# Early-level pieces pipeline: split prefetch of f and q, four steps per piece, new pacing of the interleaved generator and a later GATES

A Trainium2 kernel in Tile, reviewed for correctness before it was run.

## The reference

~~~python
import jax, jax.numpy as jnp
from jax import lax
import numpy as np
D_MODEL = 1024
BATCH = 1
SEQ = 128
DEPTH = 1
DEC_BATCH = 1
DEC_SEQ = 1024
PAST_LEN = 128
GRID_W = 64
N_HEADS_A = 8
HEAD_K = 128
HEAD_V = 128
D_A = N_HEADS_A * HEAD_V
N_GROUPS_B = 4
GROUP_B = 128
D_B = N_GROUPS_B * GROUP_B
CHUNK = 32
EPS = 1e-6
SPLITS = (D_A, 2 * D_A, 3 * D_A, 4 * D_A, 5 * D_A, 5 * D_A + D_B, 5 * D_A + 2 * D_B,
          5 * D_A + 2 * D_B + D_MODEL)
D_IN = 5 * D_A + 2 * D_B + 2 * D_MODEL
kernel_name = "hgrn2_fnet_gated_diffusion_step"
def rms_norm(x, w):
    xf = x.astype(jnp.float32)
    y = xf * lax.rsqrt(jnp.mean(xf * xf, axis=-1, keepdims=True) + EPS)
    return (y * w.astype(jnp.float32)).astype(x.dtype)
def layer_lower_bounds(lb_raw):
    p = jax.nn.softmax(lb_raw.astype(jnp.float32), axis=0)
    cs = jnp.cumsum(p, axis=0)
    return cs - cs[0:1]
def grid_pos_embed(length, d):
    rows = length // GRID_W
    r = jnp.repeat(jnp.arange(rows, dtype=jnp.float32), GRID_W)
    col = jnp.tile(jnp.arange(GRID_W, dtype=jnp.float32), rows)
    nf = d // 4
    freqs = 1.0 / (10000.0 ** (jnp.arange(nf, dtype=jnp.float32) / nf))
    def emb(p):
        a = p[:, None] * freqs[None, :]
        return jnp.concatenate([jnp.sin(a), jnp.cos(a)], axis=-1)
    return jnp.concatenate([emb(r), emb(col)], axis=-1)
def hgrn2_chunk_scan(q, log_f, k, v, s0):
    B, L, H, _ = q.shape
    n = L // CHUNK
    def to_chunks(t):
        return t.reshape(B, n, CHUNK, H, t.shape[-1]).transpose(1, 0, 3, 2, 4)
    qc, gc, kc, vc = to_chunks(q), to_chunks(log_f), to_chunks(k), to_chunks(v)
    mask = jnp.tril(jnp.ones((CHUNK, CHUNK), dtype=bool))[:, :, None]
    def step(S, inp):
        qi, gi, ki, vi = inp
        b = jnp.cumsum(gi, axis=-2)
        diff = b[..., :, None, :] - b[..., None, :, :]
        decay = jnp.exp(jnp.where(mask, diff, -jnp.inf))
        att = jnp.einsum('bhtc,bhsc,bhtsc->bhts', qi, ki, decay)
        o = (jnp.einsum('bhts,bhsv->bhtv', att, vi)
             + jnp.einsum('bhtc,bhcv->bhtv', qi * jnp.exp(b), S))
        b_last = b[..., -1:, :]
        S_new = (jnp.exp(b_last[..., 0, :])[..., None] * S
                 + jnp.einsum('bhsc,bhsv->bhcv', ki * jnp.exp(b_last - b), vi))
        return S_new, o
    S_fin, o = lax.scan(step, s0, (qc, gc, kc, vc))
    o = o.transpose(1, 0, 3, 2, 4).reshape(B, L, H, -1)
    return o, S_fin
def forget_gate(fpre, lb):
    lbh = lb.reshape(N_HEADS_A, HEAD_K)
    log_f = jnp.logaddexp(jnp.log(lbh), jnp.log1p(-lbh) + jax.nn.log_sigmoid(fpre))
    return log_f, 1.0 - jnp.exp(log_f)
def mixer(h, lb_f, lb_b, w_in, gnorm_w, w_pa, w_pb, w_o, s0_f, s0_b):
    B, L, _ = h.shape
    proj = h @ w_in
    q, ff, fb, vi, zA, u, zB, gA, gB = jnp.split(proj, SPLITS, axis=-1)
    def heads(t):
        return t.reshape(B, L, N_HEADS_A, -1).astype(jnp.float32)
    qh = jax.nn.silu(heads(q))
    vh = heads(vi)
    logf_f, k_f = forget_gate(heads(ff), lb_f)
    logf_b, k_b = forget_gate(heads(fb), lb_b)
    o_f, S_f = hgrn2_chunk_scan(qh, logf_f, k_f, vh, s0_f.astype(jnp.float32))
    o_b_rev, S_b = hgrn2_chunk_scan(qh[:, ::-1], logf_b[:, ::-1], k_b[:, ::-1], vh[:, ::-1],
                                    s0_b.astype(jnp.float32))
    o = o_f + o_b_rev[:, ::-1]
    o = o * lax.rsqrt(jnp.mean(o * o, axis=-1, keepdims=True) + EPS)
    o = o * gnorm_w.astype(jnp.float32).reshape(N_HEADS_A, HEAD_V)
    yA = (o.reshape(B, L, D_A) * jax.nn.silu(zA.astype(jnp.float32))).astype(h.dtype)
    ug = u.astype(jnp.float32).reshape(B, L, N_GROUPS_B, GROUP_B)
    yF = jnp.fft.fft2(ug, axes=(1, 3), norm='ortho').real.reshape(B, L, D_B)
    yB = (yF * jax.nn.silu(zB.astype(jnp.float32))).astype(h.dtype)
    merged = jax.nn.sigmoid(gA) * (yA @ w_pa) + jax.nn.sigmoid(gB) * (yB @ w_pb)
    return merged @ w_o, S_f, S_b
def setup_inputs(seed: int = 0) -> dict:
    key = jax.random.key(seed)
    ks = jax.random.split(key, 16)
    D = D_MODEL
    f32 = jnp.float32
    return {
        "x_prompt": jax.random.normal(ks[0], (BATCH, SEQ, D), f32),
        "x_sample": jax.random.normal(ks[1], (DEC_BATCH, DEC_SEQ, D), f32),
        "state_hgrn": 0.3 * jax.random.normal(ks[2], (DEC_BATCH, DEPTH, 2, N_HEADS_A, HEAD_K, HEAD_V), f32),
        "c": jax.random.normal(ks[3], (DEC_BATCH, D), f32),
        "c_ctx": jax.random.normal(ks[4], (D,), f32),
        "norm_w": 1.0 + 0.01 * jax.random.normal(ks[5], (DEPTH, D), f32),
        "w_ada": 0.5 * D ** -0.5 * jax.random.normal(ks[6], (DEPTH, D, 3 * D), f32),
        "b_ada": 0.02 * jax.random.normal(ks[7], (DEPTH, 3 * D), f32),
        "w_in": D ** -0.5 * jax.random.normal(ks[8], (DEPTH, D, D_IN), f32),
        "lb_raw": 0.5 * jax.random.normal(ks[9], (DEPTH, 2, D_A), f32),
        "gnorm_w": 1.0 + 0.01 * jax.random.normal(ks[10], (DEPTH, D_A), f32),
        "w_pa": D_A ** -0.5 * jax.random.normal(ks[11], (DEPTH, D_A, D), f32),
        "w_pb": D_B ** -0.5 * jax.random.normal(ks[12], (DEPTH, D_B, D), f32),
        "w_o": D ** -0.5 * jax.random.normal(ks[13], (DEPTH, D, D), f32),
        "final_norm_w": 1.0 + 0.01 * jax.random.normal(ks[14], (D,), f32),
    }
def reference(x_prompt, x_sample, state_hgrn, c, c_ctx, norm_w, w_ada, b_ada, w_in, lb_raw,
              gnorm_w, w_pa, w_pb, w_o, final_norm_w):
    D = D_MODEL
    lbs = layer_lower_bounds(lb_raw)
    xp = x_prompt
    xs = x_sample + grid_pos_embed(x_sample.shape[1], D).astype(x_sample.dtype)[None]
    Bp = xp.shape[0]
    zero_state = jnp.zeros((Bp, N_HEADS_A, HEAD_K, HEAD_V), jnp.float32)
    ctx_states = []
    for l in range(DEPTH):
        mod_p = jax.nn.silu(c_ctx) @ w_ada[l] + b_ada[l]
        sh_p, sc_p, gt_p = mod_p[:D], mod_p[D:2 * D], mod_p[2 * D:]
        hp = rms_norm(xp, norm_w[l]) * (1.0 + sc_p) + sh_p
        out_p, sf, sb = mixer(hp, lbs[l, 0], lbs[l, 1], w_in[l], gnorm_w[l], w_pa[l], w_pb[l],
                              w_o[l], zero_state, zero_state)
        xp = xp + gt_p * out_p
        ctx_states.append(jnp.stack([sf, sb], axis=1).astype(x_prompt.dtype))
        mod_s = jax.nn.silu(c) @ w_ada[l] + b_ada[l]
        sh_s, sc_s, gt_s = mod_s[:, None, :D], mod_s[:, None, D:2 * D], mod_s[:, None, 2 * D:]
        hs = rms_norm(xs, norm_w[l]) * (1.0 + sc_s) + sh_s
        out_s, _, _ = mixer(hs, lbs[l, 0], lbs[l, 1], w_in[l], gnorm_w[l], w_pa[l], w_pb[l],
                            w_o[l], state_hgrn[:, l, 0], state_hgrn[:, l, 1])
        xs = xs + gt_s * out_s
    y_prompt = rms_norm(xp, final_norm_w)
    y_sample = rms_norm(xs, final_norm_w)
    new_state = jnp.stack(ctx_states, axis=1)
    return (y_prompt, y_sample, new_state)
_drawn_inputs = setup_inputs
def setup_inputs(seed=0):
    import zlib
    import numpy as np
    out = dict(_drawn_inputs(seed))
    spreads = {}
    factors = {'state_hgrn': 200.0, 'norm_w': 16.872, 'gnorm_w': 200.0, 'final_norm_w': 179.858}
    for name, (base, spread) in spreads.items():
        noise = np.random.default_rng([zlib.crc32(name.encode()), seed]).standard_normal(out[name].shape)
        drawn = base * np.exp(spread * noise) if base else spread * noise
        out[name] = __import__('jax').numpy.asarray(drawn.astype(out[name].dtype))
    for name, factor in factors.items():
        out[name] = (out[name] * factor).astype(out[name].dtype)
    return out
~~~

## The kernel before

This version passed the check below.

Parts that the change does not touch are left out, as marked.

~~~python
from contextlib import ExitStack, contextmanager
from itertools import chain, cycle
import numpy as np
import concourse.bass as bass
import concourse.tile as tile
from concourse import mybir
from concourse._compat import with_exitstack
from concourse.masks import make_identity
F32 = mybir.dt.float32
F32R = mybir.dt.float32r
I32 = mybir.dt.int32
AF = mybir.ActivationFunctionType
ALU = mybir.AluOpType
PSUM = bass.MemoryType.PSUM
P = 128
D = 1024
KT = D // P
LC = 128
LS = 1024
T = LC + LS
NCH = T // P
TW = 384
NT = T // TW
NH = 8
NG = 4
DEPTH = 1
GRID_W = 64
ROWS = LS // GRID_W
EPS = 1e-6
LEVELS = (1, 2, 4, 8, 16)
LATE_V = (2, 3)
LATER = 60
AHEAD = 4
STEP = 6
LATE_GT = -10
POOL_ADD = (4, 4, 5)
DVE_MUL = ()
DVE_LO = (6,)
DVE_W = ()
DVE_2 = (4, 7)
SUMS = (0, 0, 0)
WARM2 = (0, 0, 0, 0, 1, 0)
WARM = (0, 0, 2, 1, 2, 2)
STARTUP = "X0 X1 X2 A0 E0 A1 A2 A3 S0 S1 M0 H0 J0 W0 Q0 R0 S2 M1 J1 I0 W1 H1 Q1 T0 R1 M2 H2 J2 W2 Q2 I1 R2 T1 M3 J3 I2 W3 H3 Q3 R3 T2 M4 H4 J4 I3 Q4 R4 T3 M5 H5 J5 I4 Q5 R5 T4 M6 H6 I5 J6 Q6 R6 T5 M7 H7 J7 Q7 I6 R7 T6 I7 T7"
PRODUCTS = (1, 5, 6, 2, 7, 4, 3)
EARLY = (1, 2, 4)
GATES = 4
LATE = (8, 16)
GRAN = 8
PIECES = ((0, 640), (640, T))
PATTERN = (['VEVVEVVEVVEVV', 'VEVLVVLEVVLVVLEVVLVVLELFLF'] + 6 * ['EYLFYLEYLFLEFFFLEFLFLF'] +
           ['YLFYLFYLFLFFFLFLFLF', 'YFYFYFFF'])
HW = T // 2
W0 = 1280
FA = 2 * T // GRAN
SW = HW // 2
H1W = 640
def view(ap, off, dims):
    return bass.AP(ap.tensor, ap.offset + off, [list(ap.ap[0])] + [list(d) for d in dims])
@with_exitstack
def diffusion_step(ctx: ExitStack, tc: tile.TileContext, xT, x_tok, w_pr, w_v, w_ada, w_ada_gt,
                   w_pab, w_o, state, vecs, b_gt, fnorm, pos_c, pos_row_t, pos_col_t, masks_i, mask_d, chan_dft, ctx_dft,
                   seq_dft, sign_row, y, new_state):
    nc = tc.nc
    def pool(name, bufs, **kw):
        return tc.tile_pool(name=name, bufs=bufs, reuse_waits="tile", **kw)
    const = ctx.enter_context(pool("const", 1))
    dram = ctx.enter_context(tc.tile_pool(name="dram", bufs=1, space=bass.MemoryType.DRAM))
    banks = {}
    def open_psum(**bufs):
        stack = ExitStack()
        for tag, n in bufs.items():
# ... lines 73 to 75 left out
    v_dr = dram.tile([NH, P, NCH, P], F32, name="v_dr")
    ya_dr = dram.tile([NH, P, T], F32, name="ya_dr")
    yb_dr = dram.tile([NG, P, T], F32, name="yb_dr")
    q_dr = dram.tile([NH, P, T], F32, name="q_dr")
    kk_dr = dram.tile([NH, P, 2, T], F32, name="kk_dr")
    qq_dr = dram.tile([NH, P, 2, T], F32, name="qq_dr")
    fa_dr = dram.tile([NH, P, 2 * T // GRAN + NCH * 32], F32, name="fa_dr")
    f_dr = dram.tile([NH, P, 2, T], F32, name="f_dr")
    gz_dr = dram.tile([NH, P, T], F32, name="gz_dr")
    u_dr = dram.tile([NG, P, T], F32, name="u_dr")
    yf_dr = dram.tile([NG, P, T], F32, name="yf_dr")
    pa_dr = dram.tile([KT, P, T], F32, name="pa_dr")
    pb_dr = dram.tile([KT, P, T], F32, name="pb_dr")
    gt_dr = dram.tile([2, D], F32, name="gt_dr")
    g_dr = dram.tile([2, KT, P, T], F32, name="g_dr")
    @contextmanager
    def later(n):
        p = tc.cur_priority
        tc.cur_priority = p + n
        yield
        tc.cur_priority = p + 1
    def dense_ps():
        return banks["d"].tile([P, 512], F32, tag="d", name="d_ps")
    def scan_ps(tag="s"):
        return banks[tag].tile([P, 512], F32, tag=tag, name=tag + "_ps")
    ident = const.tile([P, P], F32, name="ident")
    make_identity(nc, ident)
    ones = const.tile([P, P], F32, name="ones")
    nc.vector.memset(ones, 1.0)
    eps = const.tile([P, 1], F32, name="eps")
    nc.vector.memset(eps, EPS)
    small = const.tile([P, 64], F32, name="small")
# ... lines 108 to 110 left out
    pos = const.tile([P, 2 + 4 * (ROWS + GRID_W)], F32, name="pos")
# ... lines 112 to 115 left out
    m_i = const.tile([P, len(LEVELS), 32], I32, name="m_i")
    m_d = const.tile([P, 32], F32, name="m_d")
    lb = const.tile([P, 16], F32, name="lb")
    omlb = const.tile([P, 16], F32, name="omlb")
    lbw = const.tile([P, 4, 16], F32, name="lbw")
# ... lines 121 to 128 left out
    sc = const.tile([P, KT, 2], F32, name="sc")
    nc.scalar.activation(sc, cv, AF.Sigmoid)
    nc.vector.tensor_tensor(out=sc, in0=sc, in1=cv, op=ALU.mult)
    b1 = const.tile([P, 8], F32, name="b1")
    nc.vector.tensor_scalar(out=b1, in0=b_col[:, 8:16], scalar1=1.0, scalar2=None, op0=ALU.add)
    std0 = const.tile([P, 1], F32, name="std0")
# ... lines 135 to 142 left out
    h1 = [[(ha if k < 4 else hb).tile([P, H1W], F32R, name=f"h1{p}{k}") for p in "hl"] for k in range(KT)]
    h2 = [[(b12 if k < 4 else hb).tile([P, HW], F32R, name=f"h2{p}{k}") for p in "hl"] for k in range(KT)]
# ... lines 145 to 147 left out
    def load_w(src, n_kt, width, pool, raws=1, eng=nc.gpsimd, sfx="", bufs=None):
        raw = pool.tile([P, n_kt, width], F32, tag="wr", name="w_raw", bufs=raws)
        nc.sync.dma_start(raw, src)
        return split_w(raw, n_kt, width, pool, eng, sfx, bufs)
    def split_w(raw, n_kt, width, pool, eng=nc.gpsimd, sfx="", bufs=None):
        hi = pool.tile([P, n_kt, width], F32R, tag="wh" + sfx, name="w_hi", bufs=bufs)
        nc.scalar.copy(hi, raw)
        lo = pool.tile([P, n_kt, width], F32R, tag="wl" + sfx, name="w_lo", bufs=bufs)
        eng.tensor_tensor(out=lo, in0=raw, in1=hi.bitcast(F32), op=ALU.subtract)
        return hi, lo
    last_pe = []
    def queued(ins):
        if last_pe:
            tc.add_manual_dep(ins.ins, last_pe.pop().name,
# ... lines 162 to 168 left out
    def mm3(out, pairs, mm=nc.tensor.matmul, first=True, last=True, **kw):
        n = len(pairs)
        for i, (sh, sl_, mh, ml) in enumerate(pairs):
            mm(out, lhsT=sh, rhs=mh, start=first and i == 0, stop=False, **kw)
            mm(out, lhsT=sh, rhs=ml, start=False, stop=False, **kw)
            mm(out, lhsT=sl_, rhs=mh, start=False, stop=last and i == n - 1, **kw)
    with pool("st", 1, side="right") as st, pool("st2", 2, side="right") as st2:
        sc32 = st.tile([P, KT, 32], F32, name="sc32")
# ... lines 177 to 182 left out
        xs = [st.tile([P, KT, TW], F32, name=f"xs{t}") for t in range(NT)]
        rstd = st.tile([P, T], F32, name="rstd")
        WAB = 4
        last_ada = []
        def load_ada(k):
            wa = st2.tile([P, KT, 2 * P], F32, tag="wa", name="wa", bufs=WAB)
            last_ada.append(nc.sync.dma_start(wa, w_ada[k]))
            return wa
        def statistics(t):
# ... lines 192 to 194 left out
            if mode == 0:
                ssum = st2.tile([P, TW], F32, name="ssum")
            for half in range(2):
# ... lines 198 to 205 left out
                if half:
                    sq = vb.tile([P, KT, 2 * P], F32, tag=("wh", "wl", "wh")[t], name="sq2").rearrange("p k n -> p (k n)")
                    sq = sq[:, :4 * TW].rearrange("p (k t) -> p k t", t=TW)
                else:
                    sq = st2.tile([P, 4, TW], F32, name="sq", bufs=1)
# ... lines 211 to 227 left out
            rs = st2.tile([P, 3], F32, name="rs")
# ... lines 229 to 238 left out
            dg = st2.tile([P, 3, P], F32, name="dg", bufs=1)
# ... lines 240 to 242 left out
            nc.tensor.matmul(rb, lhsT=ones, rhs=dg, start=True, stop=True)
            nc.scalar.copy(rstd[:, t * TW:(t + 1) * TW], rb)
        def modulation(k, wa):
            mod = scan_ps()
            gemv(mod, wa, 2 * P)
            md = st2.tile([P, 2 * P], F32, name="md", bufs=1)
            nc.scalar.copy(md, mod[:, :2 * P])
            mc = mod[:, 2 * P:]
            for i in range(2):
                nc.tensor.matmul(mc[:, 2 * i:2 * i + 2], lhsT=md[:, i * P:(i + 1) * P], rhs=sl[:, 0:2], start=True, stop=True)
            ab = st.tile([P, 4], F32, tag=f"ab{k}", name="ab")
# ... lines 254 to 263 left out
        def normalise(k, t, ab):
            o = t * TW
            xk = xs[t][:, k, :]
            if t == 2 and k not in DVE_2:
                hi, lo = h_at(k, o, T)
                (nc.vector if k in DVE_MUL else nc.gpsimd).tensor_tensor(out=xk, in0=xk, in1=rstd[:, o:], op=ALU.mult)
                nc.scalar.activation(xk, xk, AF.Identity, bias=ab[:, 3:4], scale=ab[:, 1:2])
                nc.scalar.copy(hi, xk)
                (nc.vector if k in DVE_LO else nc.gpsimd).tensor_tensor(out=lo, in0=xk, in1=hi.bitcast(F32), op=ALU.subtract)
                return
# ... lines 274 to 283 left out
        def gate0(k, a, b):
            for i in range(2):
# ... lines 286 to 290 left out
                if k == KT - 1:
                    n = -(-(b - a) // SW)
                    w = (b - a) // n
                    for p in range(n):
                        go = va.tile([P, SW], F32, tag="vo", name="go", bufs=2)[:, :w]
# ... lines 296 to 298 left out
        e_raw = vb.tile([P, KT, 2 * P], F32, tag="wr", name="w_raw")
        e_hi, e_lo = (va.tile([P, KT, 2 * P], F32R, tag="w" + x, name="e_" + x) for x in "hl")
        was, abs_ = [], []
        for what in STARTUP.split():
# ... lines 303 to 315 left out
            elif step == "W":
                ks = slice(2 * k, 2 * k + 2)
                nc.scalar.copy(e_hi[:, ks], e_raw[:, ks])
                (nc.vector if k in DVE_W else nc.gpsimd).tensor_tensor(out=e_lo[:, ks], in0=e_raw[:, ks], in1=e_hi[:, ks].bitcast(F32), op=ALU.subtract)
            elif step in "HJI":
# ... lines 321 to 325 left out
        with later(LATER):
            for n in range(4):
                wa = st2.tile([P, KT, 2 * P], F32, tag="wa", name="wa", bufs=4)
                nc.sync.dma_start(wa, w_ada_gt[n])
                bg = st2.tile([P, TW], F32, tag="ssum", name="bg")[0:2, :2 * P]
# ... lines 331 to 333 left out
                md = st2.tile([P, 2 * P], F32, name="md", bufs=1)
                nc.scalar.copy(md, mod[:, :2 * P])
                mr = mod[0:2, 2 * P:]
                nc.tensor.matmul(mr, lhsT=sl[:, 0:2], rhs=md, start=True, stop=True)
                nc.vector.tensor_tensor(out=bg, in0=bg, in1=mr, op=ALU.add)
                nc.sync.dma_start(gt_dr[:, n * 2 * P:(n + 1) * 2 * P], bg)
    def project_v(pr, chunks):
        raw = vb.tile([P, KT, 2 * P], F32, tag="wr", name="w_raw")
        nc.sync.dma_start(raw, w_v[pr])
        hi, lo = split_w(raw, KT, 2 * P, (vb, va)[pr % 2])
        for c in chunks:
            ps = dense_ps()[:, :2 * P]
            mm3(ps, [(*h_at(k, c * P, (c + 1) * P), hi[:, k, :], lo[:, k, :]) for k in range(KT)])
            vo = va.tile([P, SW], F32, tag="vo", name="vo", bufs=2)[:, :2 * P].rearrange("p (h v) -> p h v", h=2)
# ... lines 348 to 350 left out
    for w in (0, 3, 2, 1):
        tp = tstack.enter_context(pool(f"tp{w}", 1, side="right"))
        tm[w] = [[tp.tile([P, HW], F32R, name=f"t{w}{p}{k}") for p in "hl"] for k in range(4)]
    with pool("tg", 1, side="right") as tg:
        for pr in range(NH // 2):
            with tc.issue_after(last_ada[-1].ins):
                project_v(pr, range(5 if pr in LATE_V else 0, NCH))
            for k in ((0,1,2,3), (), (), ())[pr]:
                for j in range(2):
                    js = slice(j * SW, (j + 1) * SW)
                    r = tg.tile([P, 2, 2, SW], F32, name="r")
# ... lines 362 to 366 left out
                    ts = tg.tile([P, 4, SW], F32, name="ts")
                    for w, (x0, x1) in enumerate(((r[:, 0, 1], r[:, 0, 0]), (r[:, 1, 1], ts[:, 0]), (r[:, 1, 1], r[:, 0, 1]),
                                                  (r[:, 1, 0], ts[:, 1]))):
                        nc.vector.tensor_tensor(out=ts[:, w], in0=x0, in1=x1, op=ALU.subtract)
                        hi, lo = tm[w][k]
                        nc.scalar.copy(hi[:, js], ts[:, w])
                        nc.vector.tensor_tensor(out=lo[:, js], in0=ts[:, w], in1=hi[:, js].bitcast(F32), op=ALU.subtract)
    ph1.close()
# ... lines 375 to 381 left out
    def load_head(p, hd, tags=("kk", "qq", "fa")):
        kk, qq = (p.tile([P, 2, T], F32, tag=t, name=t) for t in tags[:2])
        nc.sync.dma_start(kk, kk_dr[hd])
        nc.sync.dma_start(qq, qq_dr[hd])
        fa = p.tile([P, FA + NCH * 32], F32, tag=tags[2], name="fa")
        nc.sync.dma_start(fa, fa_dr[hd])
        return kk, qq, fa[:, :FA], fa[:, FA:].rearrange("p (c t) -> p c t", t=32)
    def flat(x):
        return x.rearrange("p d t -> p (d t)")
    def grow(ff, kk, qq, m, w=T, g=1):
        n, mg, wg = w // (2 * m), m // g, w // g
        dims = [[2 * m, n], [w + m, 2], [1, m]]
        for x, off, step in ((qq, wg + mg, -(wg + mg)), (kk, mg, wg - mg)):
            xv = view(x, 0, dims)
            nc.vector.tensor_tensor(out=xv, in0=xv, in1=view(ff, off, [[2 * mg, n], [step, 2], [0, m]]), op=ALU.mult)
        fv = [view(ff, o, [[wg, 2], [2 * mg, n]]) for o in (0, mg)]
        nc.vector.tensor_tensor(out=fv[0], in0=fv[0], in1=fv[1], op=ALU.mult)
    def halves(x, km, m, w=T):
        nc.scalar.copy(km.rearrange("p (b i m) -> p b i m", i=2, m=m), view(x, 0, [[2 * m, w // (2 * m)], [w + m, 2], [1, m]]))
    def merge(a32, m, ps, n):
        pv = ps[:, :n * 32].rearrange("p (c t) -> p c t", t=32)
# ... lines 403 to 411 left out
    def fourier():
        cu = lp.tile([P, 2, W0], F32, tag="kk", name="cu")
# ... lines 414 to 421 left out
        for g in range(NG):
            nc.sync.dma_start(u, u_dr[g])
            wk = flat(lp.tile([P, 2, W0], F32, tag="qq", name="wk"))
# ... lines 425 to 429 left out
            nc.tensor.matmul(vc[:, :2 * P], lhsT=u[:, :LC], rhs=cd, start=True, stop=True)
            nc.scalar.copy(vcs, vc[:, :2 * P])
            yc = fps()
            for i in range(2):
                nc.tensor.matmul(yc[:, :P], lhsT=vcs[:, i, :], rhs=xd[:, i, :], start=i == 0, stop=i == 1)
            nc.scalar.copy(yf[:, :LC], yc[:, :P])
            ul = u[:, LC:]
            nc.gpsimd.tensor_tensor(out=pm[:, 0, 1:512], in0=ul[:, 1:512], in1=view(u, LC + 1023, [[-1, 511]]), op=ALU.add)
# ... lines 438 to 444 left out
            nc.vector.tensor_copy(fo[:, 3, 0:1], pm[:, 1, 256:257])
            yield
            for f in range(4):
                ps = fps()
                for i in range(2):
                    nc.tensor.matmul(ps[:, i * P:(i + 1) * P], lhsT=fo[:, f, i * P:(i + 1) * P], rhs=cd[:, f // 2, :],
                                     start=True, stop=True)
                nc.scalar.copy(fo[:, f], ps[:, :2 * P])
                if f % 2:
                    yield
            ps = fps()
            nc.tensor.matmul(ps[0:1, :P], lhsT=pm[:, 0, 256:257], rhs=cd[:, 0, :], start=True, stop=True)
            nc.scalar.copy(v256, ps[0:1, :P])
            vf = fo.rearrange("p f (i c) -> p f i c", i=2)
            os_ = pm[:, 1, :257]
            for odd in range(2):
                n = 256 if odd else 257
                for f in (2 + odd, odd):
                    tab = lp.tile([P, 2, 257], F32, name="tab")
                    nc.sync.dma_start(tab, seq_dft[:, f])
                    ps = fps()
                    for i in range(2):
                        nc.tensor.matmul(ps[:, :n], lhsT=vf[:, f, i, :], rhs=tab[:, i, :n], start=i == 0,
                                         stop=i == 1 and f != 0)
                    if f == 0:
                        nc.tensor.matmul(ps[:, :n], lhsT=v256, rhs=sr, start=False, stop=True)
                    if f > 1:
                        nc.scalar.copy(os_[:, :n], ps[:, :n])
                r0 = 0 if odd else 1
                nu = 256 if odd else 255
                nc.vector.tensor_tensor(out=view(yf, LC + odd, [[2, n]]), in0=ps[:, :n], in1=os_[:, :n], op=ALU.subtract)
                nc.vector.tensor_tensor(out=view(yf, LC + 1024 - 2 * r0 - odd, [[-2, nu]]), in0=ps[:, r0:r0 + nu],
                                        in1=os_[:, r0:r0 + nu], op=ALU.add)
                if odd:
                    nc.sync.dma_start(yf_dr[g], yf)
                yield
    def pieces():
        x = lp.tile([P, 2, W0], F32, tag="qq", name="px")
        z = lp.tile([P, 2, W0], F32, tag="kk", name="pz")
        sm_ = lp.tile([P, 2, 257], F32, tag="tab", name="ps").rearrange("p a b -> p (a b)")
        todo = [(hd, t0, t1) for hd in range(NH) for t0, t1 in PIECES]
        def load(hd, t0, t1):
            w = t1 - t0
            nc.sync.dma_start(x[:, 0, :2 * w].rearrange("p (d t) -> p d t", d=2), f_dr[hd, :, :, t0:t1])
            nc.sync.dma_start(z[:, 1, :w], q_dr[hd, :, t0:t1])
        load(*todo[0])
        for i, (hd, t0, t1) in enumerate(todo):
            w, n = t1 - t0, (t1 - t0) // P
            ff, qq, kk, q, k0 = x[:, 0, :2 * w], x[:, 1, :2 * w], z[:, 0, :2 * w], z[:, 1, :w], z[:, 1, w:2 * w]
            a32 = sm_[:, :n * 32].rearrange("p (c t) -> p c t", t=32)
            fa = sm_[:, n * 32:n * 32 + 2 * w // GRAN].rearrange("p (d t) -> p d t", d=2)
            for d in range(2):
                ds, es = slice(d * w, (d + 1) * w), slice((1 - d) * w, (2 - d) * w)
                nc.scalar.activation(kk[:, ds], ff[:, ds], AF.Identity, bias=ones[:, 0:1], scale=-1.0)
                nc.vector.tensor_tensor(out=qq[:, es], in0=q, in1=ff[:, ds], op=ALU.mult)
            nc.vector.tensor_tensor(out=k0, in0=kk[:, :w], in1=kk[:, w:], op=ALU.add)
            yield
            for m, m2 in zip((0,) + EARLY, EARLY + (0,)):
                ps = scan_ps()
                within(ps, k0, q, n, nc.tensor.matmul)
                merge(a32, m, ps, n)
                if m2:
                    halves(kk, k0, m2, w)
                    halves(qq, q, m2, w)
                    grow(ff, kk, qq, m2, w)
                else:
                    nc.scalar.copy(fa, ff.rearrange("p (d t) -> p d t", d=2)[:, :, 0:w:GRAN])
                    nc.sync.dma_start(kk_dr[hd, :, :, t0:t1], kk.rearrange("p (d t) -> p d t", d=2))
                    nc.sync.dma_start(qq_dr[hd, :, :, t0:t1], qq.rearrange("p (d t) -> p d t", d=2))
                    nc.sync.dma_start(fa_dr[hd, :, :FA].rearrange("p (d t) -> p d t", d=2)[:, :, t0 // GRAN:t1 // GRAN], fa)
                    nc.sync.dma_start(fa_dr[hd, :, FA + t0 // P * 32:FA + t1 // P * 32], sm_[:, :n * 32])
                    if i + 1 < len(todo):
                        load(*todo[i + 1])
                yield
    four = chain(fourier(), pieces())
    with pool("se", 1) as se, pool("sl", 1) as sl_, pool("sp", 1) as sp:
        def split(src, eng):
            hi, lo = (sl_.tile([P, 4, P], F32R, tag=x, name="w" + x, bufs=5) for x in "hl")
            nc.scalar.copy(hi, src)
            eng.tensor_tensor(out=lo, in0=src, in1=hi.bitcast(F32), op=ALU.subtract)
            return hi, lo
        def pair(n, evacs):
            raw = sp.tile([P, KT, 2 * P], F32, name="raw")
            for d in range(2):
                ks = slice(4 * d, 4 * d + 4)
                (nc.scalar if n == 1 else nc.sync).dma_start(raw[:, ks], w_pr[n][:, ks])
            s1, s2 = (sp.tile([P, 4, P], F32, name=x) for x in ("s1", "s2"))
            (a11, a21), (a12, a22) = [[raw[:, 4 * d:4 * d + 4, i * P:(i + 1) * P] for i in range(2)] for d in range(2)]
            def weights(i):
                if i in (1, 2, 4):
                    return split({1: a11, 2: a12, 4: a22}[i], nc.gpsimd)
                out, x, y, op = {5: (s1, a21, a22, ALU.add), 6: (s2, s1, a11, ALU.subtract),
                                 7: (a21, a11, a21, ALU.subtract), 3: (s2, a12, s2, ALU.subtract)}[i]
                nc.vector.tensor_tensor(out=out, in0=x, in1=y, op=op)
                return split(out, nc.vector)
            mov = {1: h1[:4], 2: h1[4:], 3: h2[4:], 4: tm[3], 5: tm[0], 6: tm[1], 7: tm[2]}
            w = {i: weights(i) for i in PRODUCTS}
            ps, x, cs = {}, {}, {}
            def keep(i, j):
                x[i, j] = se.tile([P, SW], F32, tag=f"x{i}", name=f"x{i}", bufs=2)
                nc.scalar.copy(x[i, j], ps["a", j])
            def result(b, h, j, i, bank):
                if (b, j) not in cs:
                    cs[b, j] = se.tile([P, 2, SW], F32, tag="c", name="c", bufs=4)
                c = cs[b, j]
                if i is None:
                    nc.scalar.copy(c[:, h], ps[bank, j])
                else:
                    nc.vector.tensor_tensor(out=c[:, h], in0=ps[bank, j], in1=x[i, j], op=ALU.add)
            def done(b, j):
                evac, dst = evacs[b]
                evac(cs[b, j], j)
                nc.sync.dma_start(dst.rearrange("p (h j t) -> p h j t", h=2, j=2)[:, :, j, :], cs[b, j])
            for i in PRODUCTS:
                bank = {5: "d", 3: "d", 2: "b"}.get(i, "a")
                for j in range(2):
                    js = slice(j * SW, (j + 1) * SW)
                    if i in (1, 5, 2):
                        ps[bank, j] = any_ps()[:, :SW]
                    mm3(ps[bank, j], [(w[i][0][:, k, :], w[i][1][:, k, :], mov[i][k][0][:, js], mov[i][k][1][:, js])
                                      for k in range(4)], first=i in (1, 5, 2), skip_group_check=True)
                    if i in (1, 6, 7):
                        keep(i, j)
                    if i == 2:
                        result(0, 0, j, 1, "b")
                    elif i == 7:
                        result(1, 1, j, 7, "d")
                    elif i == 4:
                        result(1, 0, j, None, "a")
                        done(1, j)
                    elif i == 3:
                        result(0, 1, j, 6, "d")
                        done(0, j)
                if i in (() if n < 3 else (1, 5, 6, 2, 7, 3) if n < 12 else (5, 6, 2, 7, 3)):
                    next(four, None)
        def plain(c, j):
            pass
        def sigmoid(c, j):
            nc.scalar.activation(c, c, AF.Sigmoid)
        def silu(c, j, gain=None):
            sg = se.tile([P, 2, SW], F32, name="sg")
            nc.scalar.activation(sg, c, AF.Sigmoid)
            if gain is None:
                nc.gpsimd.tensor_tensor(out=c, in0=c, in1=sg, op=ALU.mult)
            else:
                nc.vector.scalar_tensor_tensor(out=c, in0=c, scalar=gain, in1=sg, op0=ALU.mult, op1=ALU.mult)
        def forget(i):
            def ev(c, j):
                nc.scalar.activation(c, c, AF.Sigmoid)
                nc.scalar.activation(c, c, AF.Identity, bias=lb[:, i:i + 1], scale=omlb[:, i:i + 1])
            return ev
        def silu_gain(hd):
            return lambda c, j: silu(c, j, gn_col[:, hd:hd + 1])
        def silu_fourier(g):
            yf = yfs[g // 2][:, g % 2]
            nc.sync.dma_start(yf, yf_dr[g])
            def ev(c, j):
                silu(c, j)
                nc.gpsimd.tensor_tensor(out=c, in0=c, in1=yf.rearrange("p (h j t) -> p h j t", h=2, j=2)[:, :, j, :],
# ... lines 604 to 606 left out
        for g in range(0, NG, 2):
            pair(n, ((plain, u_dr[g]), (plain, u_dr[g + 1])))
            n += 1
        for hd in range(NH):
            pair(n, ((silu, q_dr[hd]), (forget(hd), f_dr[hd, :, 0, :])))
            pair(n + 1, ((forget(8 + hd), f_dr[hd, :, 1, :]), (silu_gain(hd), gz_dr[hd])))
            n += 2
        for j in range(1, KT):
            if j == GATES:
                for _ in four:
                    pass
                yfs = [lp.tile([P, 2, T], F32, tag=t, name="yfs") for t in ("kk", "qq")]
                for g in range(0, NG, 2):
                    pair(n, ((silu_fourier(g), yb_dr[g]), (silu_fourier(g + 1), yb_dr[g + 1])))
                    n += 1
                first = load_head(lp, 0, ("kk", "qq", "tab"))
            pair(n, ((sigmoid, g_dr[0, j]), (sigmoid, g_dr[1, j])))
            n += 1
        tstack.close()
        pw = hstack.enter_context(pool("pw", 1, side="right"))
        def split_v(raws):
            w = []
            for i, raw in enumerate(raws):
                hi, lo = (pw.tile([P, 2, 2 * P], F32R, name=f"v{x}{i}") for x in "hl")
                nc.scalar.copy(hi, raw)
                (nc.vector if i % 2 else nc.gpsimd).tensor_tensor(out=lo, in0=raw, in1=hi.bitcast(F32), op=ALU.subtract)
                w += [(hi[:, k, :], lo[:, k, :]) for k in range(2)]
            return w
        raw = sp.tile([P, KT, 2 * P], F32, name="raw")
# ... lines 636 to 645 left out
    def scan_blocks(hd, kk, qq, fa, a32):
        kk2, qq2 = flat(kk), flat(qq)
        for m in LATE:
            ps = scan_ps()
            km = s0[0].tile([P, T], F32, name="km", bufs=2)
            halves(kk2, km, m)
            qm = s0[0].tile([P, T], F32, name="qm", bufs=1)
            halves(qq2, qm, m)
            grow(fa, kk2, qq2, m, g=GRAN)
            within(ps, km, qm, NCH, matmul)
            merge(a32, m, ps, NCH)
            yield
        att = s1.tile([P, NCH, P], F32, name="att", bufs=2)
        ps = scan_ps()
        for c in range(NCH):
            for j in range(4):
                t0, t1 = c * P + 32 * j, c * P + 32 * (j ^ 1)
                matmul(ps[32 * j:32 * j + 32, c * 32:c * 32 + 32], lhsT=kk[:, j % 2, t0:t0 + 32],
                       rhs=qq[:, 1 - j % 2, t1:t1 + 32], start=True, stop=True)
        grow(fa, kk2, qq2, 32, g=GRAN)
        for j in range(4):
            r = slice(32 * j, 32 * j + 32)
            nc.scalar.copy(att[r, :, r], a32[r])
            o = 32 * (j ^ 1)
            nc.scalar.copy(att[r, :, o:o + 32], ps[r, :NCH * 32].rearrange("p (c t) -> p c t", t=32))
        yield
        for c0, c1 in ((0, 5), (5, 9)):
            ps = scan_ps()
            for c in range(c0, c1):
                for j in range(2):
                    t0, t1 = c * P + 64 * j, c * P + 64 * (1 - j)
                    matmul(ps[64 * j:64 * j + 64, (c - c0) * 64:(c - c0) * 64 + 64], lhsT=kk[:, j, t0:t0 + 64],
                           rhs=qq[:, 1 - j, t1:t1 + 64], start=True, stop=True)
            for j in range(2):
                r = slice(64 * j, 64 * j + 64)
                nc.scalar.copy(att[r, c0:c1, 64 * (1 - j):64 * (1 - j) + 64],
                               ps[r, :(c1 - c0) * 64].rearrange("p (c t) -> p c t", t=64))
        grow(fa, kk2, qq2, 64, g=GRAN)
        tot = s1.tile([P, 2, NCH], F32, name="tot", bufs=2)
        nc.vector.tensor_copy(tot, fa.rearrange("p (d t) -> p d t", d=2)[:, :, 0:T // GRAN:P // GRAN])
        heads[hd] = (kk, qq, att, tot)
        yield
    def scan_rest(hd):
        kk, qq, att, tot = heads.pop(hd)
        vt = s1.tile([P, T], F32, name="vt").rearrange("p (c v) -> p c v", v=P)
        nc.sync.dma_start(vt, v_dr[hd])
        S = s1.tile([P, 2, KT, P], F32, name="S")
        nc.sync.dma_start(S[:, 0, 0, :], state[0, hd])
        nc.sync.dma_start(S[:, 1, KT - 1, :], state[1, hd])
        ns = s2.tile([P, TW], F32, tag="gz", name="ns", bufs=3)[:, :2 * P].rearrange("p (d v) -> p d v", d=2)
        jobs = [(0, 0), (1, 0)]
# ... lines 697 to 699 left out
        for b in range(0, len(jobs), 4):
            kt_ps = scan_ps("o")
            for n, (d, c) in enumerate(jobs[b:b + 4]):
                transpose(kt_ps[:, n * P:(n + 1) * P], in_=kk[:, d, c * P:(c + 1) * P], identity=ident)
            kts.append(s2.tile([P, HW], F32, name="kt_sb", bufs=4)[:, :4 * P].rearrange("p (c t) -> p c t", c=4))
            nc.scalar.copy(kts[-1], kt_ps)
            if b % 8:
                yield
        for b in range(0, len(jobs), 4):
            kv = scan_ps("o")
            for n, (d, c) in enumerate(jobs[b:b + 4]):
# ... lines 711 to 719 left out
            if b % 8:
                yield
        for d in range(2):
            nc.sync.dma_start(new_state[hd, d], ns[:, d, :])
        ss = s1.tile([P, NCH], F32, name="ss", bufs=2)
        ons = []
# ... lines 726 to 731 left out
        for g in range(3):
            ps = scan_ps("o")
            for c in range(3 * g, 3 * g + 3):
                oc = ps[:, (c - 3 * g) * P:(c - 3 * g + 1) * P]
                matmul(oc, lhsT=att[:, c, :], rhs=vt[:, c, :], start=True, stop=c == 0)
                if c:
                    for d in range(2):
                        matmul(oc, lhsT=qq[:, 1 - d, c * P:(c + 1) * P], rhs=S[:, d, c - 1, :], start=False, stop=d == 1)
            on = s2.tile([P, HW], F32, tag="kt_sb", name="on", bufs=4)[:, :TW].rearrange("p (c t) -> p c t", c=3)
            for c in range(3):
# ... lines 742 to 746 left out
            last = ps, on
            yield
        scaled(2, *last)
        for g in range(3):
            gz = s2.tile([P, TW], F32, name="gz", bufs=3)
            nc.sync.dma_start(gz, gz_dr[hd, :, g * TW:(g + 1) * TW])
            yt = scan_ps("o")
            for c in range(3):
                transpose(yt[:, c * P:(c + 1) * P], in_=ons[g][:, c, :], identity=ident)
            nc.vector.tensor_tensor(out=gz, in0=yt[:, :TW], in1=gz, op=ALU.mult)
            if hd == NH - 1 and g < 2:
                if g == 0:
                    ys2.append(new_y(3, 0))
                a, b = g * TW, min((g + 1) * TW, HW)
                hi, lo = (x[:, a:b] for x in ys2[3])
                nc.scalar.copy(hi, gz[:, :b - a])
                nc.vector.tensor_tensor(out=lo, in0=gz[:, :b - a], in1=hi.bitcast(F32), op=ALU.subtract)
            nc.sync.dma_start(ya_dr[hd, :, g * TW:(g + 1) * TW], gz)
            yield
    def new_y(k, h):
        return [yps[h].tile([P, HW], F32R, tag=f"y{x}{k}", name=f"y{x}{k}") for x in "hl"]
    def load_y(src, k, h, eng=nc.gpsimd):
# ... lines 769 to 771 left out
        else:
            yr = yrp.tile([P, HW], F32, name="yr", bufs=2)
            nc.sync.dma_start(yr, src[:, h * HW:(h + 1) * HW])
        nc.scalar.copy(hi, yr)
        eng.tensor_tensor(out=lo, in0=yr, in1=hi.bitcast(F32), op=ALU.subtract)
        return hi, lo
    def branch(i, j, h, ys, w, mm=matmul, new_ps=dense_ps):
        for t in range(2):
            ts, a = slice(t * SW, (t + 1) * SW), h * HW + t * SW
            gs = (gx[t] if gx else y2).tile([P, SW], F32, name="gs", bufs=3)
# ... lines 782 to 787 left out
            else:
                nc.vector.tensor_tensor(out=gs, in0=gs, in1=ps, op=ALU.mult)
                nc.gpsimd.tensor_tensor(out=out, in0=out, in1=gs, op=ALU.add)
            yield
    def load_pab(j, k0):
        return load_w(w_pab[j, :, k0:k0 + 4, :], 4, P, y2, raws=2)
    def late_v():
        for n, pr in enumerate(LATE_V):
# ... lines 796 to 799 left out
            raws = [s2.tile([P, HW], F32, tag="kt_sb", name="raw", bufs=4) for i in range(4)]
# ... lines 801 to 808 left out
            for c in range(5):
                ps = dense_ps()[:, :2 * P]
                for d in range(2):
                    mm3(ps, [(*h_at(k, c * P, (c + 1) * P), *w[k]) for k in range(4 * d, 4 * d + 4)], matmul, d == 0, d == 1)
                    if d == 0:
                        yield
                vo = s2.tile([P, TW], F32, tag="gz", name="vo", bufs=3)[:, :2 * P].rearrange("p (h v) -> p h v", h=2)
                nc.vector.tensor_copy(vo, ps.rearrange("p (h v) -> p h v", h=2))
                nc.sync.dma_start(v_dr[2 * pr:2 * pr + 2, :, c, :].rearrange("h p v -> p h v"), vo)
                yield
    def dense():
        nonlocal merged, y2, yrp
# ... lines 821 to 824 left out
        merged = mp.tile([P, KT, T], F32, name="merged")
# ... lines 826 to 828 left out
        for i, k0, src in ((1, KT, yb_dr), (0, 0, ya_dr)):
            for h in range(2):
# ... lines 831 to 834 left out
                for j in range(KT):
                    if i == 0 and h and j == AHEAD:
                        ys2.extend(load_y(ya_dr[4 + k], k, 0) for k in range(3))
                    yield from branch(i, j, h, ys, load_pab(j, k0))
    merged = y2 = yrp = None
    yps, y_raw, ys2 = [yc], [], []
# ... lines 841 to 844 left out
    for n in range(NH + 2):
        if 0 < n < NH - 1:
            loaded.append(load_head((lp, *s0)[(n + 1) % 3], n + 1, ("kk", "qq", "fa" if (n + 1) % 3 else "tab")))
        blocks = scan_blocks(n, *loaded[n]) if n < NH else iter(())
        done, rest = rest, scan_rest(n - 1) if 0 < n <= NH else iter(())
# ... lines 850 to 860 left out
    fw = op.tile([P, D], F32, name="fw")
    pc = op.tile([P, 512], F32, name="pc")
    wo = []
    def load_wo(k):
        wr = op.tile([P, D], F32, name="wr")
        nc.sync.dma_start(wr, w_o[k])
        hi, lo = (op.tile([P, D], F32R, name=f"w{x}{k}") for x in "hl")
        nc.scalar.copy(hi, wr)
        nc.vector.tensor_tensor(out=lo, in0=wr, in1=hi.bitcast(F32), op=ALU.subtract)
        wo.append((hi, lo))
# ... lines 871 to 874 left out
    def ahead(n, split):
        if n < len(steps):
            if split:
                ws.append(split_w(raws.pop(0), 4, P, y2, nc.vector))
            else:
                raws.append(y2.tile([P, 4, P], F32, tag="wr", name="w_raw"))
# ... lines 881 to 899 left out
    for c in range(NCH):
        cs_ = slice(c * P, (c + 1) * P)
        mh = o2.tile([P, KT, P], F32R, name="mh")
        ml = o2.tile([P, KT, P], F32R, name="ml")
        for ks in [slice(k, k + 1) for k in range(KT)] if c == 0 else [slice(0, KT)]:
            nc.scalar.copy(mh[:, ks, :], merged[:, ks, cs_])
            (nc.gpsimd if c else nc.vector).tensor_tensor(out=ml[:, ks, :], in0=merged[:, ks, cs_],
                                                          in1=mh[:, ks, :].bitcast(F32), op=ALU.subtract)
        if c < 2:
            gt = op.tile([P, D], F32, name="gt")
            with tc.issue_after(last_gs[LATE_GT].ins):
                nc.sync.dma_start(gt, gt_dr[c].partition_broadcast(P))
        xr = op.tile([P, D], F32, name="xr")
        with tc.issue_after(last_gs[LATE_GT].ins):
            nc.sync.dma_start(xr, x_tok[cs_, :])
        if c:
            pr_ = o2.tile([P, 512], F32, name="pr_", bufs=1)
# ... lines 917 to 921 left out
        xo = o2.tile([P, D], F32, name="xo")
        s_ = o2.tile([P, 6], F32, name="s_")
# ... lines 924 to 976 left out
def _layout(x_prompt, x_sample, state_hgrn, c, c_ctx, norm_w, w_ada, b_ada, w_in, lb_raw, gnorm_w, w_pa, w_pb, w_o,
# ... lines 978 to 985 left out
    A, B = D, D // 2
    names = dict(q=(0, A), ff=(A, 2 * A), fb=(2 * A, 3 * A), vi=(3 * A, 4 * A), zA=(4 * A, 5 * A), u=(5 * A, 5 * A + B),
                 zB=(5 * A + B, 5 * A + 2 * B), gA=(5 * A + 2 * B, 6 * A + 2 * B), gB=(6 * A + 2 * B, 7 * A + 2 * B))
    part = {k: w[:, a:b] for k, (a, b) in names.items()}
# ... lines 990 to 992 left out
    for h in range(NH):
        names += [("q", h), ("ff", h), ("fb", h), ("zA", h)]
    for j in range(1, KT):
        if j == GATES:
            names += [("zB", g) for g in range(NG)]
        names += [("gA", j), ("gB", j)]
# ... lines 999 to 1009 left out
def kernel(**inputs):
# ... lines 1011 to 1015 left out
    args = {k: nc.dram_tensor(f"in_{k}", a.shape, mybir.dt.from_np(a.dtype), kind="ExternalInput").ap()
            for k, a in arrays.items()}
    args["y"] = nc.dram_tensor("out_y", (T, D), F32, kind="ExternalOutput").ap()
    args["new_state"] = nc.dram_tensor("out_state", (NH, 2, P, P), F32, kind="ExternalOutput").ap()
# ... lines 1020 to 1026 left out
~~~

## The change

The change shortens the critical path of `pieces()`. As soon as the last early `grow` is done, the finished `kk`, `qq` and `fa` are stored and the next piece's forget gates are prefetched, while the final `within`/`merge` is still to come. That final level shares a step with the start of the next piece, so each piece takes four steps instead of five. The pacing in `pair` drops to five steps per pair from n = 7, and `GATES = 6` moves the zB pairs later, so that the pieces finish well before their buffers are needed for `yfs`.

~~~diff
--- before.py
+++ after.py
@@ -43,9 +43,9 @@
 WARM = (0, 0, 2, 1, 2, 2)
 STARTUP = "X0 X1 X2 A0 E0 A1 A2 A3 S0 S1 M0 H0 J0 W0 Q0 R0 S2 M1 J1 I0 W1 H1 Q1 T0 R1 M2 H2 J2 W2 Q2 I1 R2 T1 M3 J3 I2 W3 H3 Q3 R3 T2 M4 H4 J4 I3 Q4 R4 T3 M5 H5 J5 I4 Q5 R5 T4 M6 H6 I5 J6 Q6 R6 T5 M7 H7 J7 Q7 I6 R7 T6 I7 T7"
 PRODUCTS = (1, 5, 6, 2, 7, 4, 3)
 EARLY = (1, 2, 4)
-GATES = 4
+GATES = 6
 LATE = (8, 16)
 GRAN = 8
 PIECES = ((0, 640), (640, T))
 PATTERN = (['VEVVEVVEVVEVV', 'VEVLVVLEVVLVVLEVVLVVLELFLF'] + 6 * ['EYLFYLEYLFLEFFFLEFLFLF'] +
@@ -482,13 +482,15 @@
         x = lp.tile([P, 2, W0], F32, tag="qq", name="px")
         z = lp.tile([P, 2, W0], F32, tag="kk", name="pz")
         sm_ = lp.tile([P, 2, 257], F32, tag="tab", name="ps").rearrange("p a b -> p (a b)")
         todo = [(hd, t0, t1) for hd in range(NH) for t0, t1 in PIECES]
-        def load(hd, t0, t1):
+        def load_f(hd, t0, t1):
             w = t1 - t0
             nc.sync.dma_start(x[:, 0, :2 * w].rearrange("p (d t) -> p d t", d=2), f_dr[hd, :, :, t0:t1])
-            nc.sync.dma_start(z[:, 1, :w], q_dr[hd, :, t0:t1])
-        load(*todo[0])
+        def load_q(hd, t0, t1):
+            nc.sync.dma_start(z[:, 1, :t1 - t0], q_dr[hd, :, t0:t1])
+        load_f(*todo[0])
+        load_q(*todo[0])
         for i, (hd, t0, t1) in enumerate(todo):
             w, n = t1 - t0, (t1 - t0) // P
             ff, qq, kk, q, k0 = x[:, 0, :2 * w], x[:, 1, :2 * w], z[:, 0, :2 * w], z[:, 1, :w], z[:, 1, w:2 * w]
             a32 = sm_[:, :n * 32].rearrange("p (c t) -> p c t", t=32)
@@ -506,17 +508,21 @@
                 if m2:
                     halves(kk, k0, m2, w)
                     halves(qq, q, m2, w)
                     grow(ff, kk, qq, m2, w)
+                    if m2 == EARLY[-1]:
+                        nc.scalar.copy(fa, ff.rearrange("p (d t) -> p d t", d=2)[:, :, 0:w:GRAN])
+                        if i + 1 < len(todo):
+                            load_f(*todo[i + 1])
+                        nc.sync.dma_start(kk_dr[hd, :, :, t0:t1], kk.rearrange("p (d t) -> p d t", d=2))
+                        nc.sync.dma_start(qq_dr[hd, :, :, t0:t1], qq.rearrange("p (d t) -> p d t", d=2))
+                        nc.sync.dma_start(fa_dr[hd, :, :FA].rearrange("p (d t) -> p d t", d=2)[:, :, t0 // GRAN:t1 // GRAN], fa)
+                    yield
                 else:
-                    nc.scalar.copy(fa, ff.rearrange("p (d t) -> p d t", d=2)[:, :, 0:w:GRAN])
-                    nc.sync.dma_start(kk_dr[hd, :, :, t0:t1], kk.rearrange("p (d t) -> p d t", d=2))
-                    nc.sync.dma_start(qq_dr[hd, :, :, t0:t1], qq.rearrange("p (d t) -> p d t", d=2))
-                    nc.sync.dma_start(fa_dr[hd, :, :FA].rearrange("p (d t) -> p d t", d=2)[:, :, t0 // GRAN:t1 // GRAN], fa)
+                    if i + 1 < len(todo):
+                        load_q(*todo[i + 1])
                     nc.sync.dma_start(fa_dr[hd, :, FA + t0 // P * 32:FA + t1 // P * 32], sm_[:, :n * 32])
-                    if i + 1 < len(todo):
-                        load(*todo[i + 1])
-                yield
+        yield
     four = chain(fourier(), pieces())
     with pool("se", 1) as se, pool("sl", 1) as sl_, pool("sp", 1) as sp:
         def split(src, eng):
             hi, lo = (sl_.tile([P, 4, P], F32R, tag=x, name="w" + x, bufs=5) for x in "hl")
@@ -574,9 +580,9 @@
                         done(1, j)
                     elif i == 3:
                         result(0, 1, j, 6, "d")
                         done(0, j)
-                if i in (() if n < 3 else (1, 5, 6, 2, 7, 3) if n < 12 else (5, 6, 2, 7, 3)):
+                if i in (() if n < 3 else (1, 5, 6, 2, 7, 3) if n < 7 else (5, 6, 2, 7, 3)):
                     next(four, None)
         def plain(c, j):
             pass
         def sigmoid(c, j):
~~~

## The check

The check is the build for the chip, then a run in the instruction-level simulator with its race detector on. The run must end, and the outputs must be finite and agree with the reference within bounds. The ways it can end:

A. it passes
B. a data race: two accesses to the same memory (SBUF, PSUM or DRAM) that nothing orders, a PSUM bank conflict among them
C. a semaphore race: a wait that different increments can meet, or an increment or clear that is not ordered with a wait and can change what the wait sees
D. deadlock or hang: instructions wait on each other for ever, whether the build finds the cycle, the simulator stops, or the run times out
E. NaN or inf turns up in an output or on the way
F. wrong values: finite, but they differ from the reference by more than the check allows
G. a read of memory that was never written or still holds another tile's data, or an access out of bounds
H. the build refuses the kernel: no space, an operand or instruction that the hardware rules do not allow, or a check of the builder such as low-precision accumulation
I. the chip stops the program with an error

## The review, before the run

**Reuse inside a piece.** `load_f` overwrites `x[:, 0]`. The last readers of `ff` are `grow(ff, kk, qq, 4, w)` and the `fa` copy, both traced before it. The m = 4 trip reads only `k0`, `q` and `a32`, so the early prefetch is safe. `qq` lives in `x[:, 1]`, and 2·640 = 1280 = W0, so the load does not reach it.

`load_q` may cover part of the old `k0` when w goes from 512 to 640. It is traced after `within(ps, k0, q, ...)`, so Tile orders it. The next piece's writes of `kk` and `qq` wait for the stores. `fa` and `a32` occupy disjoint columns of `sm_` (160 + 160 ≤ 514). The stored values match the old ones, because nothing changed `kk`, `qq` or `ff` after the m2 = 4 `grow`.

**GATES.** `_layout` uses the same constant to order the weight names, so weights and pairs still agree. `yfs` and `first` still follow the drain of `four`.

**PSUM and queues.** The bank tags and matmul groups are the same. The sync queue's new order adds no cycle, since each DMA depends only on work traced earlier.

**DRAM producers against consumers.** Tile orders conflicting accesses to the same memory in the order in which they are traced. A load traced before the store of its data is not held back; the store waits for the load instead. So `load_f(hd)` must be traced after `done(0, j)` of the pair that writes `f_dr[hd, :, 1, :]`. With n starting at 0 that is pair 3 + 2·hd, at product 3, just before that pair's last `next(four, None)`.

*Generator steps.* The visible yields of `fourier` are 1 + 2 + 2 = 5 per group, so 20 in all. This fits the old pacing if n starts at 0: 20 + 16·5 = 100 steps against 99 calls before the drain.

In the new version piece i starts at call 21 + 4i, and its m2 = 4 step is call 24 + 4i. That step issues `load_f(*todo[i + 1])`. The first piece of head hd ≥ 1 is todo[2·hd], so its f load falls in call 20 + 8·hd.

*Calls per pair.* Pairs 3–6 make 6 calls each, 24 in all. Pairs 7 and up make 5. The last call of pair 3 + 2·hd, the first one after f is stored, compares with the load as follows:

- hd 1: stored before call 18, loaded at 28.
- hd 2: stored before call 29, loaded at 36.
- hd 3: stored before call 39, loaded at 44.
- hd 4: stored before call 49, loaded at 52.
- hd 5: stored before call 59, loaded at 60.
- hd 6: stored before call 69, loaded at **68**.
- hd 7: stored before call 79, loaded at **76**.

Call 68 comes after product 7 of pair 15. Product 3, whose `done(0, j)` stores `f_dr[6, :, 1, :]`, has not been traced. The load therefore reads a backward gate plane that nothing has written. Head 7 is three calls early.

The old code loaded head hd at call 20 + 10·hd: 80 against 74 for head 6 and 90 against 84 for head 7, so it was safe. Shortening pieces to four steps makes the consumer gain on the producer by two calls per head. Lowering 12 to 7 does not recover that; with 20 Fourier steps the threshold must be at most 4.

**Consequence.** `f_dr` is one DRAM tile already written for other heads, so the build need not object. The store is ordered after the load, so there is no race. The unwritten plane holds NaN in the simulator. The load into `ff` reads that NaN.

The place that deserves the least trust is the pairing of `n < 7` with the four-step piece. The remaining doubt is a yield in the omitted Fourier lines: 24 steps instead of 20 would make every load legal. A second doubt is whether the report names the unwritten read or the NaN that it yields.

A 0.16, B 0.03, C 0.01, D 0.02, E 0.41, F 0.05, G 0.30, H 0.01, I 0.01

Forecast: E

## The result

The version produced NaN or inf.

~~~text
NonfiniteError: f_dr_73 has 81920 nan elements, 50%
~~~

## The repair

A later version passed the same check. Against the failing version:

~~~diff
--- before.py
+++ after.py
@@ -575,19 +575,19 @@
                         result(0, 0, j, 1, "b")
                     elif i == 7:
                         result(1, 1, j, 7, "d")
                     elif i == 4:
                         result(1, 0, j, None, "a")
                         done(1, j)
                     elif i == 3:
                         result(0, 1, j, 6, "d")
                         done(0, j)
-                if i in (() if n < 3 else (1, 5, 6, 2, 7, 3) if n < 7 else (5, 6, 2, 7, 3)):
+                if i in (() if n < 3 else (5, 6, 2, 7, 3) if n < 13 else (5, 2, 7, 3)):
                     next(four, None)
         def plain(c, j):
             pass
         def sigmoid(c, j):
             nc.scalar.activation(c, c, AF.Sigmoid)
         def silu(c, j, gain=None):
             sg = se.tile([P, 2, SW], F32, name="sg")
             nc.scalar.activation(sg, c, AF.Sigmoid)
             if gain is None:
~~~

## Why

**The fault.** The generator `four` is advanced by `next(four, None)` inside `pair`, and the same loop of pairs writes `f_dr`. Tile orders conflicting accesses to the same memory in the order in which they are traced. A load of `f_dr` is therefore correct only if the pair that stores the data has been traced first. Nothing in the code checks that; only the count of calls against steps keeps it true.

The change made a piece four steps long instead of five, by moving `yield` into the `if m2:` branch. It also issues the f load one step before the end of a piece's work, with `load_f(*todo[i + 1])` under `if m2 == EARLY[-1]:`. A head, which has two pieces, now takes 8 steps where it took 10.

From n = 7 on, a head's two pairs still make 10 calls, through `(5, 6, 2, 7, 3)`. The reader gains two calls on the writer with every head. Lowering 12 to 7 removes one call from each of pairs 7 to 11, but that still leaves a gain of two calls per head.

**Counting.** With the visible yields, `fourier` takes 20 steps, and for heads 1 to 7 the f load of the head's first piece falls in call 20 + 8·hd. The backward plane, `f_dr[hd, :, 1, :]`, is stored by `done(0, j)` at product 3, the last product of the head's second pair.

- If the first pair has n = 0, head 6 is loaded in call 68, and its plane is stored just before call 69.
- If the first pair has n = 1, head 4 is loaded in call 52, and its plane is stored just before call 54.

In both cases the forward plane was stored one pair earlier, so only the backward half is missing.

**The message fits.** Piece `(0, 640)` loads 128 · 2 · 640 = 163840 elements. One plane is 128 · 640 = 81920, which is 50%. A second piece, with w = 512, would have given 65536. The read is therefore the first piece of some head, with one direction not yet written. The simulator fills unwritten memory with NaN, and the read of `f_dr` reports it. The late store is only ordered behind the load.

**The repair.** The one changed line is the whole cure: `(5, 6, 2, 7, 3) if n < 13 else (5, 2, 7, 3)`. From n = 13 on, a head's two pairs make 8 calls, which equals its 8 steps, so the reader no longer gains. In pairs 3 to 6, dropping product 1's call delays the reader by four calls against the failing version and so gives the stores a lead; pairs 7 to 12 keep their five calls.

With the first pair at n = 1 and 20 Fourier steps, the plane is stored just before calls 50, 58, 66 and 74 for heads 4 to 7. The loads fall in calls 52, 60, 68 and 76. With the first pair at n = 0 the lead is larger.

This is a cure: each store is now traced before its load, so Tile makes the load wait for it. `GATES = 6`, the split into `load_f` and `load_q`, the early stores and the four-step piece are all kept. Of these, the four-step piece and the early f load create the need for slower calls; `GATES` plays no part.

**Not settled.** The message does not name the head. The lines that set n and parts of `fourier` are left out, so the trip rests on the assumed start and step count. With 24 Fourier steps and a start at n = 0, every load would have been legal; the failure rules out that pair of assumptions.

## On a chip

Yes. By the order of the code, the load would take whatever bytes that part of `f_dr` held and the late store would wait behind it, so forget gates that this run had not yet computed would reach `kk`, `qq` and the scan, perhaps as finite numbers and without an error. This rests on the code; nothing shown says what unwritten DRAM holds on a chip.

## The review in hindsight

The review named both the cause and the letter. The deciding step was to set the call that loads each head's f against the call before which its backward plane is stored. From that it concluded that "Shortening pieces to four steps makes the consumer gain on the producer by two calls per head". Its prediction of an unwritten backward plane matches the 50% in the message.

One flaw is real. The figures for heads 6 and 7, and the statement that "the threshold must be at most 4", rest on n starting at 0, which the review names as an assumption but does not test. The setting line is left out, but the visible `nc.scalar if n == 1` and the `n < 3` that would then cover exactly the two u pairs suggest a start at 1.

With that start the first bad load is head 4's, and no threshold on five calls per pair would be enough: call 80 against call 76 for head 7. The same holds for "24 steps instead of 20 would make every load legal", which is true only for a start at 0. With the 20 visible Fourier steps the forecast is the same for either start.

## What to carry to other kernels

When a generator interleaves a consumer with the loop that produces its data, tracing order decides whether Tile puts the store before the load; Tile orders whatever it is given. If a change alters the steps per item or moves a load earlier, recount for every item the call that loads against the call that stores. Compare the rates as well as the first few items: here a gain of two calls per head was harmless at first and fatal some heads later. A NaN count set against the transfer's shape can narrow down what was read too soon: here it gave the piece's width and showed that one of the two planes was missing, but not which head.
